# A change to a kernel

A Trainium2 kernel in raw Bass for eight cores. Each change is traced through the code before it is run; then its result is given, and at the end why.

## The inputs

From the reference program:

~~~python
D_MODEL = 1024
BATCH = 4
SEQ = 4096
DEPTH = 2
DEC_BATCH = 128
DEC_SEQ = 1
PAST_LEN = 8192
PAGE_SIZE = 128
N_AB_LAYERS = (DEPTH + 1) // 2
N_C_LAYERS = DEPTH // 2
A_HEADS = 8
A_KV_HEADS = 2
A_HEAD_DIM = 64
A_GROUP = A_HEADS // A_KV_HEADS
WINDOW = 128
ATTN_SCALE = A_HEAD_DIM ** -0.5
NUM_BUCKETS = 32
MAX_DISTANCE = 128
A_Q = A_HEADS * A_HEAD_DIM
A_KV = A_KV_HEADS * A_HEAD_DIM
B_GROUPS = 8
B_GROUP_DIM = 64
B_WIDTH = B_GROUPS * B_GROUP_DIM
B_CHUNK = 128
AB_IN = A_Q + 2 * A_KV + 2 * B_WIDTH
AB_MIX = A_Q + B_WIDTH
C_HEADS = 8
C_KEY_DIM = 128
C_VAL_DIM = D_MODEL // C_HEADS
C_F = C_HEADS * C_KEY_DIM
C_V = C_HEADS * C_VAL_DIM
C_IN = 2 * C_F + 2 * C_V
C_CHUNK = 32
D_FF = ((8 * D_MODEL + 767) // 768) * 256
EPS = 1e-6
kernel_name = 'hybrid_swa_gmlp_hgrn2_step'
def setup_inputs(seed: int = 0) -> dict:
    key = jax.random.key(seed)
    ks = jax.random.split(key, 24)
    def nrm(k, shape, scale):
        return scale * jax.random.normal(k, shape, jnp.float32)
    wbuf = min(WINDOW, PAST_LEN)
    return {
        'x_prompt': nrm(ks[0], (BATCH, SEQ, D_MODEL), 1.0),
        'x_sample': nrm(ks[1], (DEC_BATCH, DEC_SEQ, D_MODEL), 1.0),
        'cache_k': nrm(ks[2], (N_AB_LAYERS, DEC_BATCH, wbuf, A_KV_HEADS, A_HEAD_DIM), 1.0),
        'cache_v': nrm(ks[3], (N_AB_LAYERS, DEC_BATCH, wbuf, A_KV_HEADS, A_HEAD_DIM), 1.0),
        'state_hgrn': nrm(ks[4], (N_C_LAYERS, DEC_BATCH, C_HEADS, C_KEY_DIM, C_VAL_DIM), 0.5),
        'norm_mix': 1.0 + nrm(ks[5], (DEPTH, D_MODEL), 0.05),
        'norm_ffn': 1.0 + nrm(ks[6], (DEPTH, D_MODEL), 0.05),
        'w_in_ab': nrm(ks[7], (N_AB_LAYERS, D_MODEL, AB_IN), D_MODEL ** -0.5),
        'w_out_ab': nrm(ks[8], (N_AB_LAYERS, AB_MIX, D_MODEL), AB_MIX ** -0.5),
        'q_norm': 1.0 + nrm(ks[9], (N_AB_LAYERS, A_HEAD_DIM), 0.05),
        'k_norm': 1.0 + nrm(ks[10], (N_AB_LAYERS, A_HEAD_DIM), 0.05),
        'attn_sink': nrm(ks[11], (N_AB_LAYERS, A_HEADS), 0.5),
        'rel_bias': nrm(ks[12], (NUM_BUCKETS, A_HEADS), 0.5),
        'gmlp_ln_g': 1.0 + nrm(ks[13], (N_AB_LAYERS, B_WIDTH), 0.05),
        'gmlp_ln_b': nrm(ks[14], (N_AB_LAYERS, B_WIDTH), 0.02),
        'gmlp_w_s': nrm(ks[15], (N_AB_LAYERS, B_GROUPS, B_CHUNK, B_CHUNK), B_CHUNK ** -0.5),
        'gmlp_b_s': 1.0 + nrm(ks[16], (N_AB_LAYERS, B_GROUPS, B_CHUNK), 0.1),
        'w_in_c': nrm(ks[17], (N_C_LAYERS, D_MODEL, C_IN), D_MODEL ** -0.5),
        'c_lower_bounds': nrm(ks[18], (DEPTH, C_F), 0.1),
        'c_out_norm': 1.0 + nrm(ks[19], (N_C_LAYERS, C_VAL_DIM), 0.05),
        'w_out_c': nrm(ks[20], (N_C_LAYERS, C_V, D_MODEL), C_V ** -0.5),
        'w_gate': nrm(ks[21], (DEPTH, D_MODEL, D_FF), D_MODEL ** -0.5),
        'w_up': nrm(ks[22], (DEPTH, D_MODEL, D_FF), D_MODEL ** -0.5),
        'w_down': nrm(ks[23], (DEPTH, D_FF, D_MODEL), D_FF ** -0.5),
    }
~~~

## The kernel

This version passes the check below. Parts that the changes do not touch are left out, as marked.

~~~python
from contextlib import ExitStack
import math
import numpy as np
import concourse.bass as bass
import concourse.mybir as mybir
from concourse.bass_utils import run_bass_kernel_spmd
F32 = mybir.dt.float32
BF16 = mybir.dt.bfloat16
ALU = mybir.AluOpType
AF = mybir.ActivationFunctionType
AX = mybir.AxisListType
ENGS = ("pe", "act", "dve", "pool", "sp")
# ... lines 13 to 21 left out
class Buf:
    __slots__ = ("name", "writer", "readers", "pool", "slot", "users", "done", "stream", "fin", "cap")
    def __init__(self, name, pool=None, stream=0):
        self.name, self.pool, self.stream = name, pool, stream
        self.writer, self.readers, self.slot, self.users, self.done, self.fin = None, [], None, [], 0, 0.0
    @property
    def ap(self):
        return self.pool.aps[self.slot or 0]
    @property
    def bf(self):
        return self.pool.bfs[self.slot or 0]
    @property
    def sem(self):
        return self.pool.sems[self.slot]
# ... lines 36 to 45 left out
        self.free = [(-1.0, ())] * len(aps)
        self.held, self.sems2 = {}, None
        self.order, self.nxt = {0: [], 1: [], 2: []}, {0: 0, 1: 0, 2: 0}
    def get(self, name="", stream=0, cap=None):
        b = Buf(name, self, stream)
        b.cap = cap if cap is not None else self.caps[stream] if self.caps else len(self.aps)
        self.order[stream].append(b)
        return b
# ... lines 54 to 63 left out
class Op:
    __slots__ = ("eng", "engs", "fn", "deps", "cost", "funcs", "vt", "key", "cum", "lead", "dma", "nbytes", "news", "uses",
                 "idx", "val", "sem", "need_inc", "fin", "seq", "nwait", "succ", "rt", "placed", "prio")
class Meter:
# ... lines 68 to 74 left out
    def one(self, name, a, k):
# ... lines 76 to 78 left out
        if self.eng == "pe":
# ... lines 80 to 82 left out
            else:
                mv, lt = k["rhs"], k["lhsT"]
# ... lines 85 to 107 left out
        b2 = all(v.dtype == BF16 for v in aps)
# ... lines 109 to 125 left out
class Sched:
# ... lines 127 to 134 left out
        o.fn, o.dma, o.nbytes, o.lead, o.prio = fn, dma, nbytes, lead, prio
# ... lines 136 to 179 left out
    def schedule(self):
# ... lines 181 to 208 left out
        while left:
# ... lines 210 to 266 left out
            if o.dma is not None:
                s = o.dma if isinstance(o.dma, Sem) else o.dma.sem
# ... lines 269 to 315 left out
    def emit(self, e, eng, sems):
        known = {}
        CUR[0] = e
        for o in self.q[e]:
            waits = {}
            for d in o.deps:
                if not self.needs_sync(o, d):
                    continue
                s = d.sem.sem if d.dma is not None else sems[d.eng]
# ... lines 325 to 337 left out
NCORES = 8
D = 1024
NS = 16
NTOK = 2304
# ... lines 342 to 344 left out
EPS = 1e-6
SB = "S"
class Stage:
    def __init__(self, par, kv, q, samples):
        self.par, self.kv, self.q, self.samples = par, kv, q, samples
# ... lines 350 to 352 left out
        self.col, c = {}, 0
# ... lines 354 to 362 left out
    def sl(self, b):
        return slice(self.col[b], self.col[b] + (NS if b == SB else 128))
# ... lines 365 to 394 left out
def pack_weights(w_in_ab, w_out_ab, w_in_c, w_out_c, w_gate, w_up, w_down):
# ... lines 396 to 417 left out
    for half in range(2):
# ... lines 419 to 426 left out
    for half in range(2):
        for k in range(2):
            tm("o1%d%d" % (half, k), w_out_c[0], np.arange(half * 512, half * 512 + 512), 4 * k, 4)
    for l in range(2):
# ... lines 431 to 433 left out
        for kg, n in enumerate(KG):
            for half in range(2):
                for k in range(2):
                    m = min(4, n - 4 * k)
                    tm("d%d_%d%d%d" % (l, kg, half, k), w_down[l], np.arange(half * 512, half * 512 + 512), base + 4 * k, m)
            base += n
    return np.ascontiguousarray(np.stack(out)), index
KEEP = (["o0%d%d" % (h, k) for h in range(2) for k in range(2)] + ["%s%d" % (x, p) for x in ("f", "qc", "vc", "gc") for p in range(2)] + ["gu0_%d" % j for j in range(0, 22, 2)]
        + ["gu1_%d" % j for j in range(22)] + ["d%d_%d%d%d" % (l, kg, h, k) for l in range(2) for kg in range(3) for h in range(1 + l) for k in range(2)])
PC = dict(c0=0, c1=8, on=16, lng=17, hm=21, lnb=22, gn=26, qn=58, kn=122, sk=186, tbs=194)
NPAR = 202
def build_program(NG, WIDX):
# ... lines 446 to 452 stand in the diff
    cvt_d = din("cvt", [128, 2048])
    sin_d = din("sin", [8, 128, NS, 128])
    wall = din("wall", [NG, 128, 2048])
    par_d = din("par", [128, NPAR])
    lnr_d = din("lnr", [2, 512])
    w0r_d = din("w0r", [2, 512])
    tb_d = din("tb", [2, 128, 1024])
# ... lines 460 to 466 stand in the diff
    nvs_d = dout("nvs", [NS, 128, 128])
    gv_d = dout("gv", [128, 512])
    gvs_d = dout("gvs", [NS, 512])
    sp_d = dout("stp", [8, 128, 128])
    ss_d = dout("sts", [8, 128, NS, 128])
# ... lines 472 to 475 left out
    WM = max(s.width for s in stages)
    WH = max(s.total for s in stages)
    es = ExitStack()
    with es:
        S = Sched()
# ... lines 481 to 484 left out
        def sb(name, shape, dt):
            return es.enter_context(nc.sbuf_tensor(name, list(shape), dt))
        def mkpool(name, n, size, dt, dma=False, **kw):
            t = sb(name, [128, n, size], dt)
            return Pool(name, [t[:, i, :] for i in range(n)], [mksem() for _ in range(n)] if dma else None, **kw)
        pX = mkpool("X", 12, 1024, F32, dma=True, margin=0.3)
        pW = mkpool("wt", 10, 2048, BF16, dma=True, fifo=True, margin=0.4, caps={0: 7, 1: 5})
# ... lines 492 to 498 stand in the diff
        pS = mkpool("st", 20, 16, F32)
        pM = mkpool("sm", 4, 64, F32)
        hT = [sb("hT%d" % i, [128, 8, WH if i == 0 else WM], BF16) for i in range(2)]
        aTm = sb("aTm", [128, 8, WM], BF16)
        banks = [es.enter_context(nc.psum_tensor("bank%d" % i, [128, 512], F32)) for i in range(8)]
        pB = Pool("bank", [b[:] for b in banks], psum=True, caps={0: 6, 1: 4}, margin=0.0)
        Sst = sb("Sst", [128, 8, 128], F32)
        identB = sb("identB", [128, 128], BF16)
# ... lines 507 to 513 stand in the diff
        bsG = sb("bsG", [128, 512], F32)
        par = sb("par_sb", [128, NPAR], F32)
        pp = sb("pp", [128, 32], F32)
        qkd = sb("qkd", [128, 2, 64], F32)
        esB = sb("esB", [128, 8], F32)
        es8 = sb("es8", [1, 8], BF16)
        sems = {e: es.enter_context(nc.semaphore("sem_" + e)) for e in ENGS}
        mhalf = sb("mhalf", [128, 16], F32)
# ... lines 522 to 524 left out
        for p in range(2):
            for b in list(range(6)):
                r_h[p, b] = Buf("h%d_%d" % (p, b))
        def rh(st, bl):
            return [r_h[st.par, st.col[b] // 128] for b in bl]
        r_aT = {(b, half): Buf("aT%d%d" % (b, half)) for b in range(6) for half in range(2)}
        def ra(st, bl, half):
            return [r_aT[(st.body.index(b), half)] for b in bl]
        def over(st, lo, n, bl):
            return [b for b in bl if st.sl(b).start < lo + n and st.sl(b).stop > lo]
        def cp(e, out, in_):
            return e.copy(out=out, in_=in_) if CUR[0] == "act" else e.tensor_copy(out=out, in_=in_)
        def scale_cp(e, out, in_, s):
            if CUR[0] == "act":
                return e.activation(out=out, in_=in_, func=AF.Copy, scale=s)
            return e.tensor_scalar(out=out, in0=in_, scalar1=s, scalar2=None, op0=ALU.mult)
        ANY = ("act", "dve")
        stream = [0]
        def bank():
            return pB.get("bank", stream[0])
        def rows(b):
            return NS if b == SB else 128
        outs = []
        def store(dst, src, bufs, nbytes, sem=None):
            outs.append(S.op("act", lambda e: e.dma_start(out=dst, in_=src() if callable(src) else src), r=bufs, dma=sem or bufs[0], nbytes=nbytes))
        kept, seen = {}, {}
        def load_w(name, lead=0.3, cols=2048, prio=None):
# ... lines 552 to 554 left out
            if name in kept:
                S.op("pool", lambda e: e.dma_start(out=b.ap[:, 0:cols], in_=wsc[g][:, 0:cols]), r=[kept[name]], w=[b], dma=b, nbytes=256 * cols, lead=lead)
                return b
            S.op("pool", lambda e: e.dma_start(out=b.ap[:, 0:cols], in_=wall[g][:, 0:cols]), w=[b], dma=b, nbytes=512 * cols, lead=lead, prio=prio)
            if seen[name] == 2 and name in KEEP:
                kept[name] = k = Buf("kept " + name)
                S.op("sp", lambda e: e.dma_start(out=wsc[g][:, 0:cols], in_=b.ap[:, 0:cols]), r=[b], w=[k], dma=Second(b), nbytes=256 * cols, lead=lead - 0.1)
            return b
        def load_src(pool, name, src, lead=0.3):
            b = pool.get(name, stream[0])
            S.op("pool", lambda e: e.dma_start(out=b.ap, in_=src), w=[b], dma=b, nbytes=1 << 20, lead=lead)
            return b
        def rsq(st, i, o, n, rw):
# ... lines 568 to 573 stand in the diff
            S.op("pool", lambda e: e.memset(maskT[:], 1.0), w=[r_id])
            S.op("pool", lambda e: e.affine_select(out=maskT[:], in_=maskT[:], compare_op=ALU.is_ge, fill=0.0, base=0, pattern=[[1, 128]], channel_multiplier=-1), w=[r_id])
            xt = []
            for kb in (1, 0):
                x = pX.get("tb%d" % kb)
                S.op("sp", lambda e, x=x, kb=kb: e.dma_start(out=x.ap, in_=tb_d[kb]), w=[x], dma=x, nbytes=1 << 19, prio=-2.25).deps.add(early["g0"].writer)
                S.op("act", lambda e, x=x, kb=kb: e.activation(out=Tb[kb][:].rearrange("p h q -> p (h q)"), in_=x.ap, func=AF.Exp), r=[x], w=[r_tab])
            x1 = pX.get("ws")
            S.op("sp", lambda e: e.dma_start(out=x1.ap, in_=wsT_d.rearrange("p g t -> p (g t)")), w=[x1], dma=x1, nbytes=1 << 19, prio=-2.3).deps.add(early["u1"].writer)
            S.op("pool", lambda e: e.affine_select(out=x1.ap.rearrange("p (g t) -> p g t", g=8), in_=x1.ap.rearrange("p (g t) -> p g t", g=8), compare_op=ALU.is_ge, fill=0.0, base=0,
                                                   pattern=[[0, 8], [1, 128]], channel_multiplier=-1), w=[x1])
            S.op("act", lambda e: e.copy(out=WsT[:].rearrange("p g t -> p (g t)"), in_=x1.ap), r=[x1], w=[r_ws])
            S.op("sp", lambda e: e.dma_start(out=bsG[:], in_=bsr_d), w=[r_bs], dma=s_bs, nbytes=1 << 18, prio=-2.29)
# ... lines 587 to 594 stand in the diff
                for g in range(8):
                    i = e.matmul(b3.ap[(g % 2) * 64:(g % 2) * 64 + 64, (g // 2) * 128:(g // 2 + 1) * 128], lhsT=onesB[:], rhs=WsT[:, g, :], start=True, stop=True)
                return i
            S.op("pe", mmg, r=[r_id, r_ws], w=[b3], prio=0.1)
            def bsf(e):
                for c in range(4):
                    cc = slice(c * 128, c * 128 + 128)
                    i = e.scalar_tensor_tensor(out=bsG[:, cc], in0=b3.ap[:, cc], scalar=par[:, PC["lnb"] + c:PC["lnb"] + c + 1], in1=bsG[:, cc], op0=ALU.mult, op1=ALU.add)
                return i
            S.op("dve", bsf, r=[b3, r_par], w=[r_bs])
        S.op("pool", lambda e: e.memset(identB[:], 1.0), w=[r_idb], prio=-3.0)
        S.op("pool", lambda e: e.affine_select(out=identB[:], in_=identB[:], compare_op=ALU.is_ge, fill=0.0, base=0, pattern=[[-1, 128]], channel_multiplier=1), w=[r_idb], prio=-3.0)
        S.op("pool", lambda e: e.affine_select(out=identB[:], in_=identB[:], compare_op=ALU.is_ge, fill=0.0, base=0, pattern=[[1, 128]], channel_multiplier=-1), w=[r_idb], prio=-3.0)
        S.op("pool", lambda e: e.tensor_copy(out=identF[:], in_=identB[0:16, 0:16]), r=[r_idb], w=[r_id])
        S.op("dve", lambda e: e.memset(mhalf[:], -0.5), w=[r_mh])
        for i in range(6):
            S.op("dve", lambda e, i=i: e.memset(pV.aps[i], 1.0), w=[r_v1])
            S.op("dve", lambda e, i=i: e.memset(pK.aps[i], 0.0), w=[r_k0])
        X = {}
        def first_pe(phase, s):
# ... lines 615 to 627 stand in the diff
                S.op("act", lambda e, s=s, hb=hb, x=x, n=n: e.activation(out=hb.ap[0:n], in_=x.ap[0:n], func=AF.Square, scale=1.0 / 32.0, accum_out=s.ap[0:n, 0:1]), r=[x], w=[s, hb])
                rsq(s, 0, 1, 1, n)
                S.op(ANY, lambda e, s=s, hb=hb, x=x, n=n: scale_cp(e, hb.ap[0:n], x.ap[0:n], s.ap[0:n, 1:2]), r=[x, s], w=[hb])
                def tr(e, hb=hb, b=b, n=n):
                    for k in range(8):
                        i = e.transpose(b.bf[:, k * n:(k + 1) * n], hb.ap[0:n, k * 128:(k + 1) * 128], identB[0:n, 0:n])
                    return i
                S.op("pe", tr, r=[hb, r_idb], w=[b])
                S.op("dve", lambda e, b=b, blk=blk, n=n: e.tensor_tensor(out=hT[st.par][:, :, st.sl(blk)], in0=b.bf[:, 0:8 * n].rearrange("p (k n) -> p k n", k=8),
                                                                         in1=par[:, PC["gn"] + 8 * gain:PC["gn"] + 8 * gain + 8].unsqueeze(2).broadcast_to([128, 8, n]), op=ALU.mult), r=[b, r_par], w=rh(st, [blk]))
        def mm_tok(o, st, blk, wsel, lhs, nk, start=True):
            def f(e):
                for k in range(nk):
                    i = e.matmul(o(), lhsT=lhs[:, k, st.sl(blk)], rhs=wsel(k), start=(k == 0), stop=(k == nk - 1))
                return i
            return f
        def out_proj(st, name, bl):
            for half in range(2):
                w = [load_w("%s%d%d" % (name, half, k), prio=0.06 * half + 0.03 * k + 0.15 if S.key[0] == 0 else None) for k in range(2)]
                mark.extend(x.writer for x in w)
# ... lines 648 to 653 stand in the diff
                    S.op("dve", lambda e, b=b, x=x, n=n, half=half: e.tensor_tensor(out=x.ap[0:n, half * 512:half * 512 + 512], in0=b.ap[0:n], in1=x.ap[0:n, half * 512:half * 512 + 512], op=ALU.add),
                         r=[b], w=[x])
        kT, V65 = {}, {}
        mark = []
        def l0(st):
# ... lines 659 to 663 left out
            allb = ([SB] if st.samples else []) + st.kv
            norm(st, allb, 0)
            qT = {}
            def qk(blk):
# ... lines 668 to 671 left out
                sq, t = p25.get("sq"), p12.get("qn")
# ... lines 673 to 701 left out
                bt = bank()
                c0 = 0 if full else 4
                def tr(e):
                    for c in range(c0, 5):
                        i = e.transpose(bt.bf[:, c * 128:(c + 1) * 128], t.ap[:, c * 128:(c + 1) * 128], identB[:])
                    return i
# ... lines 708 to 714 left out
            def sample_attn(bk, sq, t):
# ... lines 716 to 728 left out
                bt = bank()
# ... lines 730 to 750 left out
                bo = bank()
# ... lines 752 to 775 left out
            def gate_v(blk):
# ... lines 777 to 791 left out
                if blk == SB:
                    w0 = [p25.get("w0%d" % i) for i in range(2)]
                    for i in range(2):
                        S.op("sp", lambda e, i=i: e.dma_start(out=w0[i].ap[0:NS, 0:512], in_=bass.AP(w0r_d.tensor, i * 512, [[0, NS], [1, 512]])), w=[w0[i]], dma=w0[i], nbytes=32768)
                    S.op("pool", lambda e: e.tensor_tensor(out=gl.ap[0:n, 0:512], in0=vl.ap[0:n, 0:512], in1=w0[0].ap[0:n, 0:512], op=ALU.mult), r=[vl, w0[0]], w=[gl])
                    S.op("pool", lambda e: e.tensor_tensor(out=gl.ap[0:n, 0:512], in0=gl.ap[0:n, 0:512], in1=w0[1].ap[0:n, 0:512], op=ALU.add), r=[w0[1]], w=[gl])
                    bt = bank()
                    def tr(e):
                        for c in range(4):
                            i = e.transpose(bt.ap[:, c * NS:(c + 1) * NS], gl.ap[0:NS, c * 128:(c + 1) * 128], identF[0:NS, 0:NS])
                        return i
# ... lines 803 to 807 left out
                b2 = bank()
# ... lines 809 to 822 left out
            def attn(blk):
# ... lines 824 to 852 left out
                bt = bank()
                def tr(e):
                    for c in range(4):
                        i = e.transpose(bt.bf[:, c * 128:(c + 1) * 128], ot.ap[:, c * 128:(c + 1) * 128], identB[:])
                    return i
# ... lines 858 to 869 left out
        def ffn(st, layer, bl, gname):
# ... lines 871 to 874 left out
            for kg, nch in enumerate(KG):
                act = []
                for _ in range(nch):
# ... lines 878 to 880 left out
                    for lo, n in tl:
                        ob = over(st, lo, n, bl)
                        bg, bu = bank(), bank()
                        for b, o in ((bg, 0), (bu, 1024)):
                            def mm(e, b=b, o=o, w=w, lo=lo, n=n):
                                for k in range(8):
                                    i = e.matmul(b.ap[:, 0:n], lhsT=w.ap[:, o + k * 128:o + k * 128 + 128], rhs=hT[st.par][:, k, lo:lo + n], start=(k == 0), stop=(k == 7))
                                return i
                            S.op("pe", mm, r=[w] + rh(st, ob), w=[b])
                        t = pT.get("t", stream[0])
                        S.op("act", lambda e, t=t, bg=bg, n=n: e.activation(out=t.ap[:, 0:n], in_=bg.ap[:, 0:n], func=AF.Tanh, scale=0.5), r=[bg], w=[t])
                        S.op("dve", lambda e, t=t, bg=bg, n=n: e.scalar_tensor_tensor(out=t.ap[:, 0:n], in0=t.ap[:, 0:n], scalar=1.0, in1=bg.ap[:, 0:n], op0=ALU.add, op1=ALU.mult), r=[bg], w=[t])
                        S.op("dve", lambda e, t=t, bu=bu, a=a, lo=lo, n=n: e.tensor_tensor(out=a.ap[:, lo:lo + n], in0=t.ap[:, 0:n], in1=bu.ap[:, 0:n], op=ALU.mult), r=[t, bu], w=[a])
                    j += 1
                for half in range(2):
                    w = []
                    for k in range((nch + 3) // 4):
                        w.append(load_w("d%d_%d%d%d" % (layer, kg, half, k), cols=512 * min(4, nch - 4 * k)))
                    for blk in bl:
# ... lines 900 to 915 stand in the diff
            fb = [b for b in st.body if b != SB]
            qb = [b for b in fb if b in st.out]
            nf, nq = len(fb), len(qb)
            q0 = st.sl(qb[0]).start
            fi = {b: i for i, b in enumerate(fb)}
            last_stage = LAST in fb
            for p in range(4):
                wf, wq, wv, wg = [load_w("%s%d" % (x, p)) for x in ("f", "qc", "vc", "gc")]
                vt, gt = p25.get("vt"), p25.get("gt")
                v5 = lambda vt=vt: vt.bf.rearrange("p (b n) -> p b n", b=5)
                g5 = lambda gt=gt: gt.bf.rearrange("p (b n) -> p b n", b=5)
                s5 = 4
# ... lines 928 to 938 stand in the diff
                        evac(b, i0, len(grp), n)
                def ev_v(b, i0, m, n, vt=vt, v5=v5):
                    S.op(ANY, lambda e: cp(e, v5()[0:n, i0:i0 + m, :], b.ap[0:n, 0:256 * m].rearrange("p (i c) -> p i c", i=m)), r=[b], w=[vt])
                def ev_g(b, i0, m, n, gt=gt, g5=g5):
                    S.op("act", lambda e: e.activation(out=g5()[0:n, i0:i0 + m, :], in_=b.ap[0:n, 0:256 * m].rearrange("p (i c) -> p i c", i=m), func=AF.Tanh, scale=0.5), r=[b], w=[gt])
                hs = [head_f(st, 2 * p + hh, hh, wf, fb, nf) for hh in range(2)]
                vg(st.body, wv, ev_v)
                for hh in range(2):
                    head_q(st, hs[hh], hh, wq, qb, q0, nf)
                    if hh == 0:
                        vg(st.out, wg, ev_g)
                    head_scan(st, hs[hh], 2 * p + hh, hh, fb, qb, fi, vt, v5, gt, g5, last_stage)
            out_proj(st, "o1", st.out)
        def head_f(st, h, hh, w, fb, nf):
            th, km, Ei, sm = p25.get("th"), p25.get("km"), p25.get("Ei"), pM.get("sm")
            nt = 128 * nf
            width = nt + (NS if st.samples else 0)
            for lo, n in tiles(0, width):
# ... lines 957 to 963 left out
                S.op("act", lambda e, b=b, lo=lo, n=n: e.activation(out=th.ap[:, lo:lo + n], in_=b.ap[:, 0:n], func=AF.Tanh, scale=0.5), r=[b], w=[th])
            S.op("dve", lambda e: e.tensor_scalar(out=km.ap[:, 0:width], in0=th.ap[:, 0:width], scalar1=1.0, scalar2=pp[:, 16 + h:17 + h], op0=ALU.subtract, op1=ALU.mult), r=[th, r_pp], w=[km])
            if st.samples:
                S.op("dve", lambda e: e.tensor_scalar(out=sm.ap[:, 32:48], in0=th.ap[:, nt:nt + NS], scalar1=pp[:, 8 + h:9 + h], scalar2=pp[:, h:h + 1], op0=ALU.mult, op1=ALU.add), r=[th, r_pp], w=[sm])
            S.op("act", lambda e: e.activation(out=th.ap[:, 0:nt], in_=th.ap[:, 0:nt], func=AF.Ln, scale=pp[:, 8 + h:9 + h], bias=pp[:, h:h + 1]), r=[r_pp], w=[th])
            t3 = lambda: th.ap[:, 0:nt].rearrange("p (b n) -> p b n", b=nf)
            S.op("dve", lambda e: e.tensor_reduce(out=sm.ap[:, 0:nf], in_=t3()[:, :, 0:64], axis=AX.X, op=ALU.add), r=[th], w=[sm])
            S.op("dve", lambda e: e.tensor_tensor(out=t3()[:, :, 0], in0=t3()[:, :, 0], in1=sm.ap[:, 0:nf], op=ALU.subtract), r=[sm], w=[th])
            S.op("dve", lambda e: e.tensor_tensor_scan(out=th.ap[:, 0:nt], data0=rst[:, 0:nt], data1=th.ap[:, 0:nt], initial=0.0, op0=ALU.mult, op1=ALU.add), r=[r_id], w=[th])
            S.op("dve", lambda e: e.tensor_tensor(out=sm.ap[:, nf:2 * nf], in0=t3()[:, :, 127], in1=sm.ap[:, 0:nf], op=ALU.add), r=[th], w=[sm])
            S.op("act", lambda e: e.activation(out=Ei.ap[:, 0:nt], in_=th.ap[:, 0:nt], func=AF.Exp, scale=-1.0), r=[th], w=[Ei])
            S.op("act", lambda e: e.activation(out=th.ap[:, 0:nt], in_=th.ap[:, 0:nt], func=AF.Exp), w=[th])
            S.op("act", lambda e: e.activation(out=sm.ap[:, 16:16 + 2 * nf], in_=sm.ap[:, 0:2 * nf], func=AF.Exp), w=[sm])
            kt = p12.get("kt")
            S.op("dve", lambda e: e.tensor_tensor(out=kt.ap[:, 0:nt], in0=km.ap[:, 0:nt], in1=Ei.ap[:, 0:nt], op=ALU.mult), r=[km, Ei], w=[kt])
            if st.samples:
                S.op("dve", lambda e: e.tensor_copy(out=kt.ap[:, nt:nt + NS], in_=km.ap[:, nt:nt + NS]), r=[km], w=[kt])
            ktok = p12.get("ktok")
            bt = bank()
            def tr(e):
# ... lines 984 to 995 stand in the diff
            qt = hd["qt"] = p12.get("qt")
            nt = 128 * nf
            for lo, n in tiles(q0, st.width):
                b = bank()
                bl = over(st, lo, n, st.body)
                def mm(e, b=b, lo=lo, n=n):
                    for k in range(8):
                        i = e.matmul(b.ap[:, 0:n], lhsT=w.ap[:, hh * 1024 + k * 128:hh * 1024 + k * 128 + 128], rhs=hT[st.par][:, k, lo:lo + n], start=(k == 0), stop=(k == 7))
                    return i
                S.op("pe", mm, r=[w] + rh(st, bl), w=[b])
                m = min(n, nt - lo)
                S.op("dve", lambda e, b=b, lo=lo, m=m: e.tensor_tensor(out=qt.ap[:, lo:lo + m], in0=b.ap[:, 0:m], in1=th.ap[:, lo:lo + m], op=ALU.mult), r=[b, th], w=[qt])
                if lo + n > nt:
                    S.op(ANY, lambda e, b=b, m=m: cp(e, hd["sm"].ap[:, 48:64], b.ap[:, m:m + NS]), r=[b], w=[hd["sm"]])
        def head_scan(st, hd, h, hh, fb, qb, fi, vt, v5, gt, g5, last_stage):
            th, sm, kt, ktok, qt, t3 = [hd[x] for x in ("th", "sm", "kt", "ktok", "qt", "t3")]
            nf = len(fb)
            hs = slice(hh * 128, hh * 128 + 128)
# ... lines 1014 to 1042 left out
            if last_stage:
                store(sp_d[h], Sh, [r_s], 65536, sem=mksem())
            for grp in groups(qb, 4):
                b, m, i0 = bank(), len(grp), fi[grp[0]]
                sq, y1, y2, s, bt = p25.get("sqo"), p25.get("y1"), p12.get("y2"), pS.get("os"), bank()
# ... lines 1048 to 1056 left out
                S.op("dve", lambda e, m=m, sq=sq, s=s, o3=o3: e.tensor_reduce(out=s.ap[:, 0:m], in_=o3(sq), axis=AX.X, op=ALU.add), r=[sq], w=[s])
                rsq(s, 0, 8, m, 128)
                S.op("dve", lambda e, b=b, m=m, y1=y1, s=s, o3=o3: e.tensor_tensor(out=o3(y1), in0=c3(b, m), in1=s.ap[:, 8:8 + m].unsqueeze(2).broadcast_to([128, m, 128]), op=ALU.mult), r=[b, s], w=[y1])
                S.op("dve", lambda e, m=m, y1=y1, y2=y2, i0=i0, o3=o3: e.scalar_tensor_tensor(out=o3(y2), in0=g5()[:, i0:i0 + m, hs], scalar=1.0, in1=o3(y1), op0=ALU.add, op1=ALU.mult), r=[gt, y1], w=[y2])
                def tr(e, bt=bt, m=m, y2=y2):
                    for i in range(m):
                        r = e.transpose(bt.bf[:, i * 128:(i + 1) * 128], y2.ap[:, i * 128:(i + 1) * 128], identB[:])
                    return r
                S.op("pe", tr, r=[y2, r_id], w=[bt])
                c0 = st.sl(grp[0]).start
                S.op(ANY, lambda e, bt=bt, m=m, c0=c0: scale_cp(e, aTm[:, h, c0:c0 + 128 * m], bt.bf[:, 0:128 * m], pp[:, 24:25]), r=[bt, r_pp], w=ra(st, grp, h // 4))
            if st.samples:
                samples_scan(st, hd, h, hh, vt, v5, gt, g5)
# ... lines 1070 to 1090 stand in the diff
                            r = e.scalar_tensor_tensor(out=s3()[:, 4 * z + i], in0=s3()[:, 4 * z + i], scalar=sm.ap[:, c:c + 1], in1=b.ap[:, i * 128:(i + 1) * 128], op0=ALU.mult, op1=ALU.add)
                        return r
# ... lines 1093 to 1109 stand in the diff
            return b
        def at(phase, s):
            S.key = (phase, s)
            stream[0] = s
        at(0, 0)
        early = {}
        for i, b in enumerate(stages[0].kv):
            load_x(b, prio=-2.5 + 0.02 * i)
            if i == 0:
                S.op("sp", lambda e: e.dma_start(out=par[:], in_=par_d), w=[r_par], dma=mksem(), nbytes=512 * NPAR, prio=-2.49)
        for i, x in enumerate(("kv", "q0", "q1", "u0", "u1", "g0", "g1")):
            early[x] = load_w(x, prio=-2.5 + 0.02 * i if i < 3 else -0.06 + 0.03 * i)
        early["q0"].writer.deps.add(X[2].writer)
# ... lines 1123 to 1139 left out
        for ph, todo in enumerate(plan):
            if ph in (5, 7):
                gate = [o for o in S.all if o.engs == ("pe",)][-1]
                for dst, src in ((nks_d, ck_d), (nvs_d, cv_d)):
                    i = 0 if ph == 5 else 8
                    c = S.op("sp", lambda e, dst=dst, src=src, i=i: e.dma_start(out=dst[i:i + 8, 0:127, :], in_=src[i:i + 8]), dma=mksem(), nbytes=1 << 20, lead=-0.5)
# ... lines 1146 to 1165 left out
        with nc.Block() as block:
# ... lines 1167 to 1179 left out
            def _(e):
                S.emit("sp", e, sems)
# ... lines 1182 to 1185 left out
def kernel(x_prompt, x_sample, cache_k, cache_v, state_hgrn, norm_mix, norm_ffn, w_in_ab, w_out_ab, q_norm, k_norm,
# ... lines 1187 to 1189 left out
    x_prompt, x_sample, cache_k, cache_v, state_hgrn = map(f, (x_prompt, x_sample, cache_k, cache_v, state_hgrn))
# ... lines 1191 to 1194 left out
    par = np.zeros((128, NPAR), np.float32)
    par[:, 0:8] = clb[0].reshape(8, 128).T
    par[:, 8:16] = clb[1].reshape(8, 128).T
    par[:, 16] = f(c_out_norm)[0]
    par[:, 17:21] = lng.reshape(4, 128).T
    par[:, 22:26] = f(gmlp_ln_b)[0].reshape(4, 128).T
    for i, g in enumerate((f(norm_mix)[0], f(norm_ffn)[0], f(norm_mix)[1], f(norm_ffn)[1])):
        par[:, 26 + 8 * i:34 + 8 * i] = g.reshape(8, 128).T
    lnr = np.stack([lng, f(gmlp_ln_b)[0]])
    par[:, 58:122], par[:, 122:186], par[:, 186:194] = f(q_norm)[0], f(k_norm)[0], f(attn_sink)[0]
    w0r = np.stack([np.repeat(ws[:, 0, 0], 64), np.repeat(f(gmlp_b_s)[0][:, 0], 64)])
    tb, par[:, 194:202] = bias_tables(f(rel_bias))
    bsr = np.ascontiguousarray(np.repeat(f(gmlp_b_s)[0].reshape(4, 2, 1, 128).transpose(1, 2, 0, 3), 64, axis=1).reshape(128, 512))
    nc = build_program(wall.shape[0], widx)
    in_maps = []
# ... lines 1210 to 1224 stand in the diff
            cvt=np.ascontiguousarray(cache_v[0, c * NS:(c + 1) * NS].reshape(NS, 128, 128).transpose(1, 0, 2).reshape(128, 2048)),
            sin=np.ascontiguousarray(state_hgrn[0, c * NS:(c + 1) * NS].transpose(1, 2, 0, 3)),
            wall=wall, lnr=lnr, w0r=w0r, tb=tb.reshape(2, 128, 1024),
            wsT=np.ascontiguousarray(ws.transpose(2, 0, 1)), bsr=bsr))
# ... lines 1229 to 1235 stand in the diff
    nvs = np.concatenate([r[c]["nvs"] for c in range(NCORES)], axis=0).reshape(1, 128, 128, 2, 64)
    gv = np.stack([r[2 * b + 1]["gv"] for b in range(4)])[None]
    gvs = np.concatenate([r[c]["gvs"] for c in range(NCORES)], axis=0)[None, :, None, :]
    stp = np.stack([r[2 * b + 1]["stp"] for b in range(4)])[None]
    sts = np.concatenate([r[c]["sts"].transpose(2, 0, 1, 3) for c in range(NCORES)], axis=0)[None]
    return tuple(np.ascontiguousarray(a, dtype=np.float32) for a in (y, ys, nk, nv, nks, nvs, gv, gvs, stp, sts))
~~~

## The check

Each version is built for the chip and then run in the instruction-level simulator with its race detector on. The run must end, and the outputs must be finite and agree with the reference within bounds. A version can fail by a data race, a semaphore race, a deadlock, NaN or inf, wrong values, a read of memory that it has not written, or a refusal by the build. The simulator fills memory that was never written with NaN and refuses most reads of bytes that still belong to an earlier tile.

## Change 1, to the kernel above

~~~diff
--- before.py
+++ after.py
@@ -446,7 +446,8 @@
     nc = bass.Bass("TRN2", target_bir_lowering=False)
     din = lambda name, shape: nc.dram_tensor(name, list(shape), F32, kind="ExternalInput").ap()
     dout = lambda name, shape: nc.dram_tensor(name, list(shape), F32, kind="ExternalOutput").ap()
-    xin = din("xin", [NTOK + NS, D])
+    xin = din("xin", [NTOK, D])
+    xs_d = din("xs", [128, 256])
     ck_d = din("ck", [NS, 127, 128])
     cv_d = din("cv", [NS, 127, 128])
     ckt_d = din("ckt", [128, 2048])
@@ -460,7 +461,7 @@
     wsT_d = din("wsT", [128, 8, 128])
     bsr_d = din("bsr", [128, 512])
     y_d = dout("y", [2048, D])
-    ys_d = dout("ys", [NS, D])
+    ys_d = dout("ys", [128, 256])
     nk_d = dout("nk", [128, 128])
     nv_d = dout("nv", [128, 128])
     nks_d = dout("nks", [NS, 128, 128])
@@ -492,7 +493,7 @@
         pH = mkpool("hb", 3, 1024, BF16)
         pA = mkpool("af", 10, WM, BF16)
         pT = mkpool("ft", 2, 512, F32)
-        p25 = mkpool("p25", 11, 640, F32, dma=True)
+        p25 = mkpool("p25", 10, 640, F32, dma=True)
         p12 = mkpool("p12", 13, 640, BF16)
         pK = mkpool("kT", 6, 256, BF16)
         pV = mkpool("vt", 6, 130, BF16)
@@ -507,7 +508,10 @@
         identF = sb("identF", [16, 16], F32)
         maskT = sb("maskT", [128, 128], F32)
         rst = sb("rst", [128, 640], BF16)
-        id16 = sb("id16", [128, 16, 16], F32)
+        qz0 = sb("qz", [128, 16, 32], F32)
+        sumF = sb("sumF", [128, 4, 32], F32)
+        selB = sb("selB", [128, 16], BF16)
+        mask4 = sb("mask4", [128, 4], BF16)
         onesB = sb("onesB", [128, 64], BF16)
         Tb = [sb("Tb%d" % i, [128, 8, 128], BF16) for i in range(2)]
         WsT = sb("WsT", [128, 8, 128], BF16)
@@ -568,6 +572,7 @@
             S.op("pool", lambda e: e.tensor_scalar(out=st.ap[0:rw, i:i + n], in0=st.ap[0:rw, i:i + n], scalar1=EPS, scalar2=None, op0=ALU.add), w=[st])
             S.op("pool", lambda e: e.tensor_tensor(out=st.ap[0:rw, o:o + n], in0=st.ap[0:rw, i:i + n], in1=mhalf[0:rw, 0:n], op=ALU.pow), r=[r_mh], w=[st])
         r_idb, r_id, r_par, r_c, r_ws, r_bs, r_tab, r_es, r_pp, r_mh, r_v1, r_k0 = [Buf(n) for n in ("idb", "id", "par", "c", "ws", "bs", "tab", "es", "pp", "mh", "v1", "k0")]
+        r_sel, r_qz = Buf("sel"), Buf("qz")
         r_hS = [Buf("S%d" % h) for h in range(8)]
         s_bs, s_vr = [mksem() for _ in range(2)]
         def setup():
@@ -587,8 +592,12 @@
             S.op("dve", lambda e: e.memset(onesB[:], 1.0), w=[r_id])
             S.op("dve", lambda e: e.memset(rst[:], 1.0), w=[r_id])
             S.op("dve", lambda e: e.memset(rst[:].rearrange("p (b n) -> p b n", b=5)[:, :, 0:1], 0.0), w=[r_id])
-            S.op("pool", lambda e: e.memset(id16[:], 0.0), w=[r_id])
-            S.op("pool", lambda e: e.memset(id16[:].rearrange("p a b -> p (a b)")[:, 0:256:17], 1.0), w=[r_id])
+            S.op("pool", lambda e: e.memset(qz0[:], 0.0), w=[r_qz])
+            for j in range(4):
+                jj = slice(32 * j, 32 * j + 32)
+                S.op("dve", lambda e, j=j, jj=jj: e.tensor_copy(out=sumF[jj], in_=identB[jj, jj].unsqueeze(1).broadcast_to([32, 4, 32])), r=[r_idb], w=[r_sel])
+                S.op("dve", lambda e, j=j, jj=jj: e.tensor_copy(out=selB[jj, :], in_=identB[jj, 32 * j:32 * j + 16]), r=[r_idb], w=[r_sel])
+                S.op("dve", lambda e, j=j, jj=jj: e.tensor_copy(out=mask4[jj, :], in_=identB[jj, 36 * j:36 * j + 4]), r=[r_idb], w=[r_sel])
             S.op("dve", lambda e: e.memset(Sst[:], 0.0), w=r_hS)
             b3 = bank()
             def mmg(e):
@@ -615,13 +624,40 @@
             return next(o for o in S.all if o.key == (phase, s) and o.engs == ("pe",))
         def load_x(blk, prio=None, gate=None):
             X[blk] = b = pX.get("X%s" % blk)
-            r0 = NTOK if blk == SB else blk * 128
-            n = rows(blk)
-            o = S.op("sp", lambda e: e.dma_start(out=b.ap[0:n], in_=xin[r0:r0 + n, :]), w=[b], dma=b, nbytes=n * 4096, lead=0.6, prio=prio)
+            o = S.op("sp", lambda e: e.dma_start(out=b.ap[:, 0:256] if blk == SB else b.ap, in_=xs_d if blk == SB else xin[blk * 128:blk * 128 + 128, :]),
+                     w=[b], dma=b, nbytes=1 << 17 if blk == SB else 1 << 19, lead=0.6, prio=prio)
             if gate is not None:
                 o.deps.add(gate)
+        def strip(st):
+            return slice(st.col[SB], st.col[SB] + 32)
+        def norm_s(st, gain):
+            x = X[SB]
+            s, hb, b, b2 = pS.get("nsS"), pH.get("hbS"), bank(), bank()
+            S.op("act", lambda e: e.activation(out=hb.ap[:, 0:256], in_=x.ap[:, 0:256], func=AF.Square, scale=1.0 / 32.0, accum_out=s.ap[:, 0:1]), r=[x], w=[s, hb])
+            S.op("pe", lambda e: e.matmul(b2.ap[:, 0:1], lhsT=sumF[:].rearrange("p a b -> p (a b)"), rhs=s.ap[:, 0:1], start=True, stop=True), r=[s, r_sel], w=[b2])
+            S.op("dve", lambda e: e.tensor_scalar(out=s.ap[:, 2:3], in0=b2.ap[:, 0:1], scalar1=EPS, scalar2=None, op0=ALU.add), r=[b2], w=[s])
+            S.op("pool", lambda e: e.tensor_tensor(out=s.ap[:, 1:2], in0=s.ap[:, 2:3], in1=mhalf[:, 0:1], op=ALU.pow), r=[r_mh], w=[s])
+            S.op(ANY, lambda e: scale_cp(e, hb.ap[:, 0:256], x.ap[:, 0:256], s.ap[:, 1:2]), r=[x, s], w=[hb])
+            def tr(e):
+                for h in range(2):
+                    i = e.transpose(b.bf[:, h * 128:(h + 1) * 128], hb.ap[:, h * 128:(h + 1) * 128], identB[:])
+                return i
+            S.op("pe", tr, r=[hb, r_idb], w=[b])
+            S.op("dve", lambda e: e.tensor_tensor(out=hT[st.par][:, :, st.sl(SB)].rearrange("p (h j) n -> p h j n", h=2), in0=b.bf[:, 0:256].rearrange("p (h j n) -> p h j n", h=2, j=4)[:, :, :, 0:NS],
+                                                  in1=par[:, PC["gn"] + 8 * gain:PC["gn"] + 8 * gain + 8].rearrange("p (h j) -> p h j", h=2).unsqueeze(3).broadcast_to([128, 2, 4, NS]), op=ALU.mult),
+                 r=[b, r_par], w=rh(st, [SB]))
+        def mm_strip(b, lhs, w, nk, st):
+            def f(e):
+                for k in range(nk):
+                    for j in range(4):
+                        i = e.matmul(b.ap[32 * j:32 * j + 32, 0:128], lhsT=lhs(k), rhs=w[k // 4].ap[:, (k % 4) * 512 + j * 128:(k % 4) * 512 + j * 128 + 128], start=(k == 0), stop=(k == nk - 1))
+                return i
+            return f
         def norm(st, bl, gain):
             for blk in bl:
+                if blk == SB:
+                    norm_s(st, gain)
+                    continue
                 n = rows(blk)
                 x = X[blk]
                 s, hb, b = pS.get("ns"), pH.get("hb"), bank()
@@ -648,6 +684,11 @@
                 for blk in bl:
                     n = rows(blk)
                     b = bank()
+                    if blk == SB:
+                        x = X[blk]
+                        S.op("pe", mm_strip(b, lambda k: aTm[:, k, strip(st)], w, 8, st), r=w + ra(st, [blk], 0) + ra(st, [blk], 1), w=[b])
+                        S.op("dve", lambda e, b=b, x=x, half=half: e.tensor_tensor(out=x.ap[:, half * 128:half * 128 + 128], in0=b.ap[:, 0:128], in1=x.ap[:, half * 128:half * 128 + 128], op=ALU.add), r=[b], w=[x])
+                        continue
                     S.op("pe", mm_tok(lambda b=b, n=n: b.ap[0:n], st, blk, lambda k, w=w: w[k // 4].ap[:, (k % 4) * 512:(k % 4) * 512 + 512], aTm, 8),
                          r=w + ra(st, [blk], 0) + ra(st, [blk], 1), w=[b])
                     x = X[blk]
@@ -900,16 +941,19 @@
                         n = rows(blk)
                         b = bank()
                         def mm(e, b=b, blk=blk, n=n, w=w, act=act, nch=nch):
+                            if blk == SB:
+                                return mm_strip(b, lambda k: act[k].ap[:, strip(st)], w, nch, st)(e)
                             for k in range(nch):
                                 i = e.matmul(b.ap[0:n], lhsT=act[k].ap[:, st.sl(blk)], rhs=w[k // 4].ap[:, (k % 4) * 512:(k % 4) * 512 + 512], start=(k == 0), stop=(k == nch - 1))
                             return i
                         S.op("pe", mm, r=w + act, w=[b])
                         x = X[blk]
-                        xs = lambda x=x, n=n, half=half: x.ap[0:n, half * 512:half * 512 + 512]
-                        S.op("dve", lambda e, b=b, n=n, xs=xs: e.scalar_tensor_tensor(out=xs(), in0=b.ap[0:n], scalar=0.5, in1=xs(), op0=ALU.mult, op1=ALU.add), r=[b], w=[x])
+                        wd = 128 if blk == SB else 512
+                        xs = lambda x=x, wd=wd, half=half: x.ap[:, half * wd:half * wd + wd]
+                        S.op("dve", lambda e, b=b, wd=wd, xs=xs: e.scalar_tensor_tensor(out=xs(), in0=b.ap[:, 0:wd], scalar=0.5, in1=xs(), op0=ALU.mult, op1=ALU.add), r=[b], w=[x])
                         if layer == 1 and kg == 2 and half == 1:
                             dst = ys_d if blk == SB else y_d[(blk - 2) * 128:(blk - 1) * 128, :]
-                            store(dst, lambda x=x, n=n: x.ap[0:n], [x], n * 4096)
+                            store(dst, lambda x=x, blk=blk: x.ap[:, 0:256] if blk == SB else x.ap, [x], 1 << 17 if blk == SB else 1 << 19)
                             del X[blk]
         def l1(st):
             norm(st, st.body, 2)
@@ -928,11 +972,12 @@
                 def vg(bl, w, evac):
                     for grp in groups([b for b in bl if b != SB], 2) + ([[SB]] if SB in bl else []):
                         b = bank()
-                        n = rows(grp[0])
+                        n = 128
                         def mm(e, b=b, grp=grp, n=n, w=w):
                             for i, blk in enumerate(grp):
                                 for k in range(8):
-                                    r = e.matmul(b.ap[0:n, i * 256:(i + 1) * 256], lhsT=hT[st.par][:, k, st.sl(blk)], rhs=w.ap[:, k * 256:(k + 1) * 256], start=(k == 0), stop=(k == 7))
+                                    lt = hT[st.par][:, k, st.sl(blk)] if blk != SB else hT[st.par][:, k, strip(st)].unsqueeze(1).broadcast_to([128, 4, 32])
+                                    r = e.matmul(b.ap[0:n, i * 256:(i + 1) * 256], lhsT=lt, rhs=w.ap[:, k * 256:(k + 1) * 256], start=(k == 0), stop=(k == 7))
                             return r
                         S.op("pe", mm, r=[w] + rh(st, grp), w=[b])
                         i0 = s5 if grp[0] == SB else fi[grp[0]]
@@ -984,12 +1029,13 @@
                 for i in range(nf):
                     r = e.transpose(bt.bf[:, i * 128:(i + 1) * 128], kt.ap[:, i * 128:(i + 1) * 128], identB[:])
                 if st.samples:
-                    r = e.transpose(bt.bf[0:NS, 512:640], kt.ap[:, nt:nt + NS], identB[:])
+                    for j in range(4):
+                        r = e.transpose(bt.bf[32 * j:32 * j + NS, 512:640], kt.ap[:, nt:nt + NS], identB[:])
                 return r
             S.op("pe", tr, r=[kt, r_id], w=[bt])
             S.op(ANY, lambda e: cp(e, ktok.ap[:, 0:nt], bt.bf[:, 0:nt]), r=[bt], w=[ktok])
             if st.samples:
-                S.op(ANY, lambda e: cp(e, ktok.ap[0:NS, 512:640], bt.bf[0:NS, 512:640]), r=[bt], w=[ktok])
+                S.op(ANY, lambda e: cp(e, ktok.ap[:, 512:640], bt.bf[:, 512:640]), r=[bt], w=[ktok])
             return dict(th=th, sm=sm, kt=kt, ktok=ktok, t3=t3, pe=S.all[-1] if st.samples else None)
         def head_q(st, hd, hh, w, qb, q0, nf):
             th = hd["th"]
@@ -1070,21 +1116,21 @@
         def samples_scan(st, hd, h, hh, vt, v5, gt, g5):
             sm, ktok = hd["sm"], hd["ktok"]
             hs = slice(hh * 128, hh * 128 + 128)
-            qm = p25.get("qm")
-            q3 = lambda: qm.ap[:, 0:256].rearrange("p (a b) -> p a b", a=NS)
-            S.op(("dve", "pool"), lambda e: e.tensor_tensor(out=q3(), in0=sm.ap[:, 48:64].unsqueeze(2).broadcast_to([128, NS, NS]), in1=id16[:], op=ALU.mult), r=[sm, r_id], w=[qm])
+            q3 = qz0
+            S.op("dve", lambda e: e.tensor_copy(out=q3[:].rearrange("p a b -> p (a b)")[:, 0:512:33], in_=sm.ap[:, 48:64]), r=[sm], w=[r_qz])
             bo = bank()
+            vd = pH.get("vd")
+            S.op(("dve", "pool"), lambda e: e.tensor_tensor(out=vd.ap[:, 0:512].rearrange("p (a n) -> p a n", a=4), in0=v5()[:, 4, hs].unsqueeze(1).broadcast_to([128, 4, 128]),
+                                                            in1=mask4[:].unsqueeze(2).broadcast_to([128, 4, 128]), op=ALU.mult), r=[vt, r_sel], w=[vd])
             for q in range(2):
                 si = pX.get("Sin")
                 s3 = lambda si=si: si.ap.rearrange("p (n e) -> p n e", n=8)
                 o = S.op("sp", lambda e, q=q, s3=s3: e.dma_start(out=s3(), in_=sin_d[h, :, 8 * q:8 * q + 8, :]), w=[si], dma=si, nbytes=1 << 19, lead=0.05)
                 o.deps.add(hd["pe"])
-                vd = pH.get("vd")
-                S.op(("dve", "pool"), lambda e, vd=vd, q=q: e.tensor_tensor(out=vd.ap[0:NS].rearrange("p (a n) -> p a n", a=8), in0=v5()[0:NS, 4, hs].unsqueeze(1).broadcast_to([NS, 8, 128]),
-                                                                           in1=identB[0:NS, 8 * q:8 * q + 8].unsqueeze(2).broadcast_to([NS, 8, 128]), op=ALU.mult), r=[vt, r_id], w=[vd])
                 for z in range(2):
                     b = bank()
-                    S.op("pe", lambda e, b=b, vd=vd, z=z: e.matmul(b.ap, lhsT=ktok.ap[0:NS, 512:640], rhs=vd.ap[0:NS, z * 512:z * 512 + 512], start=True, stop=True), r=[ktok, vd], w=[b])
+                    pr = slice(64 * q + 32 * z, 64 * q + 32 * z + NS)
+                    S.op("pe", lambda e, b=b, pr=pr: e.matmul(b.ap, lhsT=ktok.ap[pr, 512:640], rhs=vd.ap[pr, 0:512], start=True, stop=True), r=[ktok, vd], w=[b])
                     def upd(e, b=b, q=q, z=z, s3=s3):
                         for i in range(4):
                             c = 32 + 8 * q + 4 * z + i
@@ -1093,17 +1139,18 @@
                     S.op("dve", upd, r=[b, sm], w=[si])
                     def mo(e, q=q, z=z, s3=s3):
                         for i in range(4 * z, 4 * z + 4):
-                            r = e.matmul(bo.ap[0:NS, 0:128], lhsT=q3()[:, 8 * q + i, :], rhs=s3()[:, i], start=(q == 0 and i == 0), stop=(q == 1 and i == 7))
+                            j = i % 4
+                            r = e.matmul(bo.ap[32 * j:32 * j + 32, 0:128], lhsT=q3[:, 8 * q + i, :], rhs=s3()[:, i], start=(q == 0 and i < 4), stop=(q == 1 and i > 3))
                         return r
-                    S.op("pe", mo, r=[qm, si], w=[bo])
+                    S.op("pe", mo, r=[r_qz, si], w=[bo])
                 store(ss_d[h, :, 8 * q:8 * q + 8, :], s3, [si], 1 << 19)
             sq, s, y2, bt = p25.get("sqS"), pS.get("oS"), p12.get("y2S"), bank()
-            S.op("act", lambda e: e.activation(out=sq.ap[0:NS, 0:128], in_=bo.ap[0:NS, 0:128], func=AF.Square, scale=128.0 ** -0.5, accum_out=s.ap[0:NS, 0:1]), r=[bo], w=[sq, s])
-            rsq(s, 0, 8, 1, NS)
-            S.op("dve", lambda e: e.tensor_scalar(out=sq.ap[0:NS, 0:128], in0=bo.ap[0:NS, 0:128], scalar1=s.ap[0:NS, 8:9], scalar2=None, op0=ALU.mult), r=[bo, s], w=[sq])
-            S.op("dve", lambda e: e.scalar_tensor_tensor(out=y2.ap[0:NS, 0:128], in0=g5()[0:NS, 4, hs], scalar=1.0, in1=sq.ap[0:NS, 0:128], op0=ALU.add, op1=ALU.mult), r=[gt, sq], w=[y2])
-            S.op("pe", lambda e: e.transpose(bt.bf[:, 0:NS], y2.ap[0:NS, 0:128], identB[0:NS, 0:NS]), r=[y2, r_id], w=[bt])
-            S.op(ANY, lambda e: scale_cp(e, aTm[:, h, st.sl(SB)], bt.bf[:, 0:NS], pp[:, 24:25]), r=[bt, r_pp], w=ra(st, [SB], h // 4))
+            S.op("act", lambda e: e.activation(out=sq.ap[:, 0:128], in_=bo.ap[:, 0:128], func=AF.Square, scale=128.0 ** -0.5, accum_out=s.ap[:, 0:1]), r=[bo], w=[sq, s])
+            rsq(s, 0, 8, 1, 128)
+            S.op("dve", lambda e: e.tensor_scalar(out=sq.ap[:, 0:128], in0=bo.ap[:, 0:128], scalar1=s.ap[:, 8:9], scalar2=None, op0=ALU.mult), r=[bo, s], w=[sq])
+            S.op("dve", lambda e: e.scalar_tensor_tensor(out=y2.ap[:, 0:128], in0=g5()[:, 4, hs], scalar=1.0, in1=sq.ap[:, 0:128], op0=ALU.add, op1=ALU.mult), r=[gt, sq], w=[y2])
+            S.op("pe", lambda e: e.matmul(bt.ap[:, 0:NS], lhsT=y2.ap[:, 0:128], rhs=selB[:], start=True, stop=True), r=[y2, r_sel], w=[bt])
+            S.op(ANY, lambda e: scale_cp(e, aTm[:, h, st.sl(SB)], bt.ap[:, 0:NS], pp[:, 24:25]), r=[bt, r_pp], w=ra(st, [SB], h // 4))
         def load_ln(prio=None):
             b = pX.get("ln")
             S.op("sp", lambda e: e.dma_start(out=b.ap, in_=bass.AP(lnr_d.tensor, 0, [[0, 128], [1, 1024]])), w=[b], dma=b, nbytes=1 << 19, lead=0.2, prio=prio)
@@ -1210,15 +1257,16 @@
     for c in range(NCORES):
         b, half = c // 2, c % 2
         t0 = half * 2048
-        xin = np.zeros((NTOK + NS, D), np.float32)
+        xin = np.zeros((NTOK, D), np.float32)
         lo = t0 - 256
         src_lo = max(lo, 0)
         xin[src_lo - lo:NTOK] = x_prompt[b, src_lo:t0 + 2048]
-        xin[NTOK:] = x_sample[c * NS:(c + 1) * NS, 0]
+        xs = np.zeros((4, 32, 2, 128), np.float32)
+        xs[:, 0:NS] = x_sample[c * NS:(c + 1) * NS, 0].reshape(NS, 2, 4, 128).transpose(2, 0, 1, 3)
         pc = par.copy()
         pc[:, PC["hm"]] = NEG if half == 0 else 0.0
         in_maps.append(dict(
-            xin=xin, par=pc,
+            xin=xin, xs=xs.reshape(128, 256), par=pc,
             ck=np.ascontiguousarray(cache_k[0, c * NS:(c + 1) * NS, 1:].reshape(NS, 127, 128)),
             cv=np.ascontiguousarray(cache_v[0, c * NS:(c + 1) * NS, 1:].reshape(NS, 127, 128)),
             ckt=np.ascontiguousarray(cache_k[0, c * NS:(c + 1) * NS].reshape(NS, 128, 128).transpose(2, 0, 1).reshape(128, 2048)),
@@ -1229,7 +1277,7 @@
     res = run_bass_kernel_spmd(nc, in_maps, core_ids=list(range(NCORES)))
     r = res.results
     y = np.stack([np.concatenate([r[2 * b]["y"], r[2 * b + 1]["y"]], axis=0) for b in range(4)])
-    ys = np.concatenate([r[c]["ys"] for c in range(NCORES)], axis=0)[:, None, :]
+    ys = np.concatenate([r[c]["ys"].reshape(4, 32, 2, 128)[:, 0:NS].transpose(1, 2, 0, 3).reshape(NS, D) for c in range(NCORES)], axis=0)[:, None, :]
     nk = np.stack([r[2 * b + 1]["nk"].reshape(128, 2, 64) for b in range(4)])[None]
     nv = np.stack([r[2 * b + 1]["nv"].reshape(128, 2, 64) for b in range(4)])[None]
     nks = np.concatenate([r[c]["nks"] for c in range(NCORES)], axis=0).reshape(1, 128, 128, 2, 64)
~~~

### Trace

1. Hunks in order.
- Drams: `xin` shrinks to [2304, 1024], `xs_d` [128, 256] is new, and `ys_d` becomes [128, 256].
- Pools: `p25` goes from 11 to 10 slots.
- Constants: `id16` goes; `qz0`, `sumF`, `selB`, `mask4` come, with Bufs `r_sel` and `r_qz`.
- Sample rows: `load_x`, `norm_s`, `strip` and `mm_strip` put samples at partitions 32j+n, 256 columns wide.
- `out_proj` and `ffn`: sample branches, x columns half*128.
- `vg`: stationary operand is a 32-column strip repeated four times, 128 rows evacuated.
- `head_f`: four transposes into `bt.bf[32j:32j+16, 512:640]`, then a copy of all 128 partitions.
- `samples_scan`: one `vd` per head, four column tiles in `bo`, fold by `selB`.
- Host: packs `xs`, unpacks `ys`.

2. Space: 2560 B leave with the `p25` slot and 1024 B with `id16`. `qz0` adds 2048, `sumF` 512, `selB` 32, `mask4` 8. The net is 984 B per partition less, so space does not grow.

3. Does the layout agree? Host `reshape(NS, 2, 4, 128).transpose(2, 0, 1, 3)` gives xs[j, n, h, c] = feature h*512+j*128+c. In `norm_s`, transpose h puts partition 32j+n at column h*128+32j+n, and the output view (h j) gives k = 4h+j, starting at feature 128k. It agrees for j=0 to j=3. `mm_strip` takes weight columns (k%4)*512+j*128, for output feature half*512+j*128+c, added at x columns half*128. The host unpack is the inverse.

4. Constants. `selB[jj]` = identB[jj, 32j:32j+16] gives 1 at (32j+n, n). `mask4` takes columns 36j..36j+3, so row 32j+n is 1 where n = 4j+i. For j=3 the columns are 108 to 111, rows 96+12 to 96+15, samples 12 to 15. `sumF` row 32j+r is 1 at every column with m%32 = r, so the matmul sums four strips. All are written under `r_sel` after `r_idb`.

5. Scan. The slice `0:512:33` has 16 positions, 0, 33, ..., 495, which is b=a in each row of 32. The base `64q+32z` is 0, 32, 64 or 96, a legal row start. For q=1, z=0, pr is 64:80, and the mask selects samples 8 to 11; `upd` uses c = 32+8+i. These agree.

6. Accumulation in `bo`: sample 8q+i goes to quadrant j = i%4. Starts fall on q=0, i=0..3, one per quadrant; stops on q=1, i=4..7. Could one start clear another group's bits? The Trainium skill's PSUM page limits the clearing to the bank times the quadrants written, so four groups in four quadrants are independent. The same holds for `mm_strip`, where start is k==0 for each j.

7. `qz0` is rewritten for each head. The copy has w=[r_qz], `mo` has r=[r_qz, si]; the next copy depends on these readers. Off-diagonal zeros stay from the memset. No race remains. `vd` is read by four matmuls and released after them, with 512 of its 1024 columns in use.

8. `p25` with 10 slots: one head pair holds vt, gt, and two each of th, km, Ei, eight in all. The scan adds rr, sqo and y1, or sqS; `qm` is gone. km and Ei end with `kt`. The scheduler's slot rule is left out, so no cycle can be shown.

9. Which bytes feed the pad rows? `strip(st)` spans col[SB]..col[SB]+32, but `norm_s` writes only `st.sl(SB)`, 16 columns, and aTm gets 16 too. Columns +16..+31 hold whatever an earlier stage left. With s5=4 and four blocks, col[SB] would be 512, so 528..543 matter. A five-block stage writes them in aTm and in the `af` slots. For `hT[1]` it depends on the sample stage's parity and the other stage's width, in lines left out.

10. Do bad pad values stay in the pad? In `norm_s` the sum matmul contracts all 128 partitions; 0 times NaN is NaN, so one NaN pad row spoils every row. In the `selB` fold y2 pad rows include `g5()[:, 4, hs]`, from the `hT` strip, and a NaN there spoils all samples. Zero o rows do not protect. The strips must therefore be finite. This stays open.

11. `head_f` in samples. The writes are `bt.bf[32 * j:32 * j + NS, 512:640]` for j=0..3: partitions 0-15, 32-47, 64-79, 96-111. The copy is `cp(e, ktok.ap[:, 512:640], bt.bf[:, 512:640])`, reading also 16-31, 48-63, 80-95 and 112-127. Who wrote those? The other transposes cover bf columns 0..nt-1, at most 511 with nf=4. So nothing in this use of the bank writes them; they are the earlier tenant's bytes 1024..1279, or unwritten.

12. What are they as numbers? Most tenants (`vg`, `mm` in ffn, head_f projections with n up to 512) leave fp32 sums. Read as bf16, each word's low half is mantissa bits from the sum. One pattern in 256 has all eight exponent bits set, which is inf or NaN. There are 64 pad partitions times 64 words = 4096 low halves, about 16 such values per copy, over eight heads. So a NaN or inf written into `ktok` is close to certain when the tenant held fp32. If no tenant had written, the copy is a read of memory that the kernel has not written.

13. Does it travel? `pr` takes only 16 rows of each quadrant, so pad rows of `ktok` are never contracted. The final values are not harmed by it; only a check on the way would see it. The old line read 0:NS alone, fully written.

14. `norm_s` on operands: PE reads fp32 `sumF` and fp32 s, the result is read from PSUM by DVE, pow runs on Pool from SBUF. No Pool op touches PSUM. The PSUM output of the `selB` matmul is read as fp32. All are legal.

15. Weighing. Index algebra, PSUM groups and ordering close. The certain oddity is the copy in step 11, which takes another tenant's fp32 bits as bf16 and so makes NaN or inf on the way; second is the strip of step 9, which would spread NaN through the sum matmul if its columns held NaN. Both point to a non-finite value. A pass is possible if only values that reach outputs count and a wider stage wrote the strip first. The forecast leans to NaN or inf.

Verdict before the run: it produces NaN or inf (chance of passing: 45 in 100).

### Result

The version was refused by the build.

~~~text
AssertionError: matmul: the stationary operand (lhsT) lowers to [[5120, 128], [0, 4], [1, 32]], which must be a [K, M] pattern with exactly one free dimension (got 3 dims including the partition dim); slice or rearrange lhsT so its free dims merge (the compiler back end: "RHS AP can only have one free dimension")
  line 1214, in build_program: @block.tensor
  line 1216, in _: S.emit("pe", e, sems)
  line 333, in emit: ins = o.fn(eng)
  line 980, in mm: r = e.matmul(b.ap[0:n, i * 256:(i + 1) * 256], lhsT=lt, rhs=w.ap[:, k * 256:(k + 1) * 256], start=(k == 0), stop=(k == 7))
~~~

## Trying a fix

The message refuses the stationary operand of the matmul in `vg`, message line 980. In `[[5120, 128], [0, 4], [1, 32]]`, 5120 is the row of `hT`, 8 times 640 elements, with 128 partitions. The pair 0, 4 is the broadcast and 1, 32 is the strip. A step of 0 cannot merge with a step of 1, so two free dimensions remain where `lhsT` may have one. The change set this off with `.unsqueeze(1).broadcast_to([128, 4, 32])`. A repair must still put the product on all four quadrants, since `evac` reads 128 rows. Four matmuls per k, each with the plain strip and output rows 32j to 32j+31, do that, as `mm_strip` does, without another buffer or copy. The other printed `lhsT` operands have one free dimension; both free dimensions of `sumF` merge.

~~~diff
--- before.py
+++ after.py
@@ -977,6 +977,9 @@
                             for i, blk in enumerate(grp):
                                 for k in range(8):
-                                    lt = hT[st.par][:, k, st.sl(blk)] if blk != SB else hT[st.par][:, k, strip(st)].unsqueeze(1).broadcast_to([128, 4, 32])
-                                    r = e.matmul(b.ap[0:n, i * 256:(i + 1) * 256], lhsT=lt, rhs=w.ap[:, k * 256:(k + 1) * 256], start=(k == 0), stop=(k == 7))
+                                    if blk == SB:
+                                        for j in range(4):
+                                            r = e.matmul(b.ap[32 * j:32 * j + 32, i * 256:(i + 1) * 256], lhsT=hT[st.par][:, k, strip(st)], rhs=w.ap[:, k * 256:(k + 1) * 256], start=(k == 0), stop=(k == 7))
+                                    else:
+                                        r = e.matmul(b.ap[0:n, i * 256:(i + 1) * 256], lhsT=hT[st.par][:, k, st.sl(blk)], rhs=w.ap[:, k * 256:(k + 1) * 256], start=(k == 0), stop=(k == 7))
                             return r
                         S.op("pe", mm, r=[w] + rh(st, grp), w=[b])
~~~

Each `lhsT` now has one free dimension of 32 columns, and the four groups start in separate quadrants, so no start clears another group's bits. No space is added; the sample group has 32 matmuls in place of 8. The refusal hid the run itself: the pad columns of the strip and the pad rows copied into `ktok` may be unwritten, non-finite or unordered. That leaves the outcome close to even. Chance of passing: 56 in 100.

The patched version produced NaN or inf.

~~~text
NonfiniteError: bank5 has 11 nan elements, 0.067138671875%
~~~

### A second try, on top of the first

The run shows that the first fault is gone and that it hid another: the refusal has cleared and values are now computed. The new message names `bank5`, 11 NaN elements and 0.067138671875%. Eleven divided by that share is 16384, or 128 rows of 128 elements, the shape of `bt.bf[:, 512:640]` in `head_f`. Steps 11 and 12 of the trace found this copy: the four transposes fill 16 rows of each quadrant, and the other 64 rows hold an earlier user's fp32 words, read as bf16. The match with this copy is likely rather than proved, as the message names no line. The change set it off by widening the copy from 0:NS to all rows. The matmuls through `pr` use only the filled rows, so four copies of those rows supply all that is needed.

~~~diff
--- before.py
+++ after.py
@@ -1039,5 +1039,6 @@
             S.op(ANY, lambda e: cp(e, ktok.ap[:, 0:nt], bt.bf[:, 0:nt]), r=[bt], w=[ktok])
             if st.samples:
-                S.op(ANY, lambda e: cp(e, ktok.ap[:, 512:640], bt.bf[:, 512:640]), r=[bt], w=[ktok])
+                for j in range(4):
+                    S.op(ANY, lambda e, j=j: cp(e, ktok.ap[32 * j:32 * j + NS, 512:640], bt.bf[32 * j:32 * j + NS, 512:640]), r=[bt], w=[ktok])
             return dict(th=th, sm=sm, kt=kt, ktok=ktok, t3=t3, pe=S.all[-1] if st.samples else None)
         def head_q(st, hd, hh, w, qb, q0, nf):
~~~

Each copy reads only the 16 rows that its transpose wrote, and `w=[ktok]` keeps the four in order, also across engines. The matmuls through `pr` read the same rows. Three more operations per head change the schedule a little, and no space is added. What remains is the `hT` strip: its 16 pad columns must be finite and ordered, which rests on left-out lines. The outlook is fairly good. Chance of passing: 73 in 100.

The patched version passed the check.

With the first try alone the build went through and the run stopped at a non-finite bank; with the row-limited copies added the check passes. The count of 16384 did not single out this copy, since the new reads of `b.ap[:, 0:128]` after `mm_strip` and of `bo.ap[:, 0:128]` have the same size. The second patch changes only the copy into `ktok`, so the pass is what bears out the reading of the message, which named no line. The patch cures both faults for the check and was not run on a chip. It gives up the single wide copy and keeps the change's layout. The pass also shows that the pad columns of the `hT` strip, left open in both forecasts, did no harm in the check. What keeps them finite stands in left-out lines, so nothing printed shows that they are always written first.

## Why change 1 failed

The rule comes from the build's own message: the stationary operand of a matmul may have one free dimension. Two free dims merge only if the outer step equals the extent that the inner dim covers; here that would need an outer step of 32. Before the change the sample block used the plain slice `hT[st.par][:, k, st.sl(blk)]`, which has one.

`sumF[:].rearrange("p a b -> p (a b)")` in `norm_s` is the contrast: its four copies are real memory, 4 times 32 contiguous elements, so its dims merge to one of 128.

The second fault, which the refusal hid, breaks another rule: an instruction that evacuates a bank should not take in elements that this use of the bank did not write, unless they do not belong to an earlier tile and what they hold is known to be finite. What lies in the other rows here is an earlier user's fp32 sums, which can read as NaN in bf16. The check objects to the non-finite values in what is read, even though no output depends on them. The old copy was safe because it took rows 0:NS, all written by its transpose.

On a chip. The build refuses this version, so no program exists and nothing reaches a chip.

The trace in hindsight. No step tested the new stationary operand of `vg`. Step 1 describes it as "a 32-column strip repeated four times" and no later step returns to it. Step 14 says "All are legal" after looking only at `norm_s` and the `selB` fold. The printed `.unsqueeze(1).broadcast_to([128, 4, 32])` already gives a step-0 dim beside a step-1 dim, which cannot merge.

Steps 11 to 13 found the second fault: the unwritten pad rows of `bt.bf[:, 512:640]`, harmless to the final values and visible to a check on the way. Step 12's "about 16 such values per copy" counts inf and NaN together and assumes evenly spread low bits; the run reported 11 NaN elements, the same order of size.

Step 9's concern about the strip did not show: the patched version still reads those pad columns and passed. Step 15 ranked the two suspicions in the right order, but it never weighed a refusal by the build, which came before either could show.

To carry over. When a change feeds a matmul's lhsT through `unsqueeze` and `broadcast_to`, write out its step and count pairs and check that the free dims merge into one. A step-0 repeat ahead of a 32-column slice does not merge. When a copy out of PSUM is widened, check that every row and column it reads was written in this use of the bank, or does not belong to an earlier tile and is known to be finite, even if nothing reads the extra elements afterwards.
